# A change to a kernel

A Trainium2 kernel in Tile. Each change is traced through the code before it is run; then its result is given, and at the end why.

## The inputs

From the reference program:

~~~python
D_MODEL = 1024
BATCH = 1
SEQ = 512
DEPTH = 2
N_A = DEPTH // 2
N_B = DEPTH - N_A
N_VRES = max(N_A - 1, 0)
HEAD_DIM = 64
N_HEADS = D_MODEL // HEAD_DIM
D_FF = 4 * D_MODEL
DECAY_LORA = 64
AAA_LORA = 64
MV_LORA = 32
GATE_LORA = 160
Q_BLOCK = 128
N_MOD = 6
NORM_EPS = 1e-6
GN_EPS = 64e-5
L2_EPS = 1e-12
DEPTH_2 = 1
DN_HEADS = 8
DN_HEAD_DIM = 128
DN_WIDTH = DN_HEADS * DN_HEAD_DIM
CONV_K = 5
CHUNK = 64
MLA_HEADS = 8
Q_LORA = 512
KV_LORA = 256
NOPE_DIM = 128
ROPE_DIM = 64
V_DIM = 128
QK_DIM = NOPE_DIM + ROPE_DIM
MLA_WIDTH = MLA_HEADS * V_DIM
ROPE_THETA = 10000.0
N_EXPERTS = 16
CAPACITY_FACTOR = 2
D_EXPERT = 1024
N_BRANCHES = 2
EPS = 1e-6
IN_SPLITS = (3 * DN_WIDTH,
             DN_WIDTH,
             2 * DN_HEADS,
             2 * DN_HEADS,
             Q_LORA,
             KV_LORA,
             ROPE_DIM,
             N_BRANCHES * D_MODEL)
N_IN = sum(IN_SPLITS)
_drawn_inputs = setup_inputs
def setup_inputs(seed=0):
    out = dict(first_inputs(seed))
    for name, value in second_inputs(seed + 1).items():
        if name != "x":
            out[name + "_2"] = value
    return out
def setup_inputs(seed=0):
    import zlib
    import numpy as np
    out = dict(_drawn_inputs(seed))
    spreads = {}
    factors = {'rw_w1': 8.0,
     'rw_w2': 8.0,
     'rw_kk': 5.01,
     'rw_ka': 4.448,
     'rw_lnw': 4.926,
     'rw_lnb': 8.0,
     'kv_norm_g': 8.0,
     'kv_mod_b': 8.0,
     'kv_kg': 8.0,
     'fx_qg': 8.0,
     'final_g': 2.766,
     'b_mod_2': 3.941,
     'g_mix_2': 5.59,
     'a_log_2': 2.767,
     'dn_o_gain_2': 7.481,
     'q_gain_2': 8.0,
     'w_uq_2': 4.487,
     'kv_gain_2': 8.0,
     'g_ffn_2': 4.936}
    for name, (base, spread) in spreads.items():
        noise = np.random.default_rng([zlib.crc32(name.encode()), seed]).standard_normal(out[name].shape)
        drawn = base * np.exp(spread * noise) if base else spread * noise
        out[name] = __import__('jax').numpy.asarray(drawn.astype(out[name].dtype))
    for name, factor in factors.items():
        out[name] = (out[name] * factor).astype(out[name].dtype)
    return out
~~~

## The kernel

This version passes the check below. Parts that the changes do not touch are left out, as marked.

~~~python
import contextlib
import itertools
import numpy as _np
import concourse.bass as bass
import concourse.bacc as _bacc
import concourse.tile as _tile
from concourse import mybir
from concourse.bass_utils import run_bass_kernel_spmd as _run
F32 = mybir.dt.float32
F32R = mybir.dt.float32r
I32 = mybir.dt.int32
AF = mybir.ActivationFunctionType
OP = mybir.AluOpType
AX = mybir.AxisListType
PSUM = bass.MemoryType.PSUM
DRAM = bass.MemoryType.DRAM
D = 1024
T = 512
KT = 8
NF = 23
NS = 24
NG = 12
EPS = 1e-6
PL = 2
C1 = 3
BY = 50
BT = 150
BR = 0
CUT = (0, 4, 6, 8)
LE = (0, 3, 4, 5)
RR = 13
GA = 2
BU = 0
FP = (2,)
FQ = ()
FG = ()
G4 = 3
GC = (0, 0, 0, 0, 1, 2, 2, 0)
SK = (0, 0)
SR = (0, 0)
SP0 = (2, 2)
SP1 = (0, 0)
SC = (0, 0)
SM = (1, 1)
PIN = mybir.EngineType.DVE
SI = 16
S_T = 0
BG = 50
QB = 3
PQ = 0
NP = ()
NM = ()
MB = "f"
MA = 2
LQ = lambda nc: nc.gpsimd
LK = lambda nc: nc.vector
DM = 1
GQ = (0, 3)
AH = 3
def _consts():
    c = {}
    i = _np.arange(128)
    c["ident"] = _np.eye(128)
    c["ones"] = _np.ones((128, 128))
    s, t = (i % 64)[:, None], _np.arange(64)[None, :]
    c["gmask"] = _np.concatenate([s < t, s <= t], 1)
    s1 = _np.tile((_np.arange(512) % 64 != 0)[None], (128, 1))
    for nh in (1, 2):
        hs, sl = _np.zeros((128, 2, 32)), _np.zeros((128, 8, nh))
        for hd in range(nh):
            for a in range(2):
                for b in (0, 16):
                    hs[hd * 64:hd * 64 + 128 // nh, a, nh * a + hd + b] = 1
                    for j in range(4):
                        sl[32 * j + nh * a + hd + b, 4 * a + j, hd] = 1
        c[f"hsum{nh}"], c[f"hsel{nh}"] = hs.reshape(128, 64), sl.reshape(128, 8 * nh)
    c["part"] = _np.stack([i % 32 >= 16, _np.where(i % 32 < 16, 1, -1)], 1)
    s2 = _np.concatenate([_np.zeros((128, 384)), _np.where(i[None, :] <= i[:, None], 0.0, -1e30)], 1)
    c["bo2"] = i[:, None] // 64 == _np.arange(2)[None]
    c["modsel"] = (i[:, None] % 32 == i[None, :] % 32) * 1.0
    c["le"] = i[:, None] <= i[None, :]
    c["lt"] = i[:, None] < i[None, :]
    c["ge"] = i[:, None] >= i[None, :]
    c["gt"] = i[:, None] > i[None, :]
    c["qscale"] = _np.where(i[:, None] % 16 == 0, 128.0 ** -0.5, 1.0)
    c["invf"] = (10000.0 ** (-(i % 32) / 32.0))[:, None]
    rot = _np.zeros((128, 128))
    for m in range(128):
        rot[m + 32 if m % 64 < 32 else m - 32, m] = -1.0 if m % 64 < 32 else 1.0
    c["rot"] = rot
    c["iota64"] = _np.tile(_np.arange(1, 65)[None], (128, 1))
    vals = [1e-6, 64e-5, 4e-6]
    c["eps"] = _np.tile(_np.array(vals)[None], (128, 1))
    out, off, o = [], {}, 0
    for k, v in c.items():
        v = v.astype(_np.float32)
        out.append(v)
        off[k] = (o, v.shape[1])
        o += v.shape[1]
    masks = _np.stack([s1, s2]).astype(_np.float32)
    return _np.ascontiguousarray(_np.concatenate(out, 1)), off, masks
_COLS = [
    ("c", 8), ("c_2", 8), ("mod_b", 96), ("norm_mix_g", 16), ("norm_mlp_g", 16),
    ("rw_mu", 48), ("rw_w0", 8), ("rw_a0", 8), ("rw_kk", 8), ("rw_ka", 8), ("rw_rk", 8),
    ("rw_lnw", 8), ("rw_lnb", 8),
    ("kv_norm_g", 8), ("kv_mod_b", 16), ("final_g", 8), ("b_mod_2", 48), ("g_mix_2", 8),
    ("g_ffn_2", 8), ("conv_w_2", 120), ("g_final_2", 8), ("q_gain_2", 4), ("kv_gain_2", 2),
    ("dn_o_gain_2", 1),
]
_HEADS = [("kv_kg", 64, 2), ("fx_qg", 64, 2), ("kv_fb", 16, 1)]
def _pcols(inp):
    out, off, o = [], {}, 0
    for n, k in _COLS:
        out.append(_np.asarray(inp[n]).reshape(k, 128).T)
        off[n] = o
        o += k
    for n, k, r in _HEADS:
        v = _np.concatenate([_np.asarray(inp[n]).reshape(k)] * r)
        v = _np.concatenate([v, _np.zeros(128 - v.size, v.dtype)])
        out.append(v[:, None])
        off[n] = o
        o += 1
    return _np.ascontiguousarray(_np.concatenate(out, 1)), off
class K:
    def __init__(self, tc, nc, A, coff, poff):
        self.tc, self.nc, self.A = tc, nc, A
        self.coff, self.poff = coff, poff
        self.n = 0
        self.fs = self.fb = False
        self.hold = None
        self.nt = 0
    def nm(self, s="t"):
        self.n += 1
        return f"{s}{self.n}"
    def s(self, dt=F32, shape=None):
        if self.fs:
            return self.fp.tile([128, 512], dt, name=self.nm("f"), tag="f")
        return self.sp.tile([128, 512] if shape is None else shape, dt, name=self.nm("s"), tag="s")
    def psr(self):
        return self.bank("b")
    def ps(self):
        return self.bank("f" if self.fb else "b")
    def cst(self, name):
        o, w = self.coff[name]
        return self.C[:, o:o + w]
    def mask(self, i):
        t = self.wp.tile([128, 512], F32, name=self.nm("mask"), bufs=1)
        self.nc.sync.dma_start(t, self.A["masks"][i])
        return t
    def col(self, name, i=0, n=1):
        o = self.poff[name] + i
        return self.P[:, o:o + n]
    def open_weights(self, wel=2048):
        self.wel = wel
        self.wcm = self.tc.tile_pool(name=self.nm("wp"), bufs=2, side="right", reuse_waits="tile")
        self.wp = self.wcm.__enter__()
    def close_weights(self):
        self.wcm.__exit__(None, None, None)
    def wsplit(self, src, shape, lo_eng=None):
        nc = self.nc
        raw = self.wp.tile(shape, F32, name=self.nm("wr"), tag="wr")
        hi = self.wp.tile(shape, F32R, name=self.nm("wh"), tag="wh")
        lo = self.wp.tile(shape, F32R, name=self.nm("wl"), tag="wl")
        for sl, ap in src:
            nc.sync.dma_start(raw[:, :, sl], ap)
        nc.scalar.activation(hi, raw, AF.Copy)
        (lo_eng or nc.vector).tensor_tensor(lo, raw, hi.bitcast(F32), op=OP.subtract)
        return hi, lo
    def split(self, src, hi=None, lo=None, lo_eng=None):
        nc = self.nc
        hi = hi or self.s(F32R)
        lo = lo or self.s(F32R)
        nc.scalar.activation(hi, src, AF.Copy)
        (lo_eng or nc.vector).tensor_tensor(lo, src, hi.bitcast(F32), op=OP.subtract)
        return hi, lo
    def dense_fm(self, W, h, n0, n1, use, kt0=0):
        self.dense_cols(W, h, [[(c, min(128, n1 - c))] for c in range(n0, n1, 128)], use, kt0)
    def dense_cols(self, W, h, tiles, use, kt0=0):
# ... lines 179 to 207 left out
    def dense_tm(self, W, h, n0, n1, use):
        self.dense_tmc(W, h, [[(c, 512)] for c in range(n0, n1, 512)], use)
# ... lines 210 to 232 left out
    def headsum(self, pss, sqs, a, nh):
        for j, sq in enumerate(sqs):
            self.nc.tensor.matmul(pss[32 * j:32 * j + 32], self.cst(f"hsum{nh}")[:, a * 32:a * 32 + 32], sq,
                                  start=(a == 0), stop=(a == 1), skip_group_check=True)
# ... lines 237 to 249 left out
        def get(i):
            o = (i % 4) * 128
            pt = self.ps()
            nc.tensor.matmul(pt, sel[i // 4][:, o:o + 128], rr, start=True, stop=True)
            return pt
        return get
    def mod_setup(self):
        nc = self.nc
        self.crep = {}
        for n in ("c", "c_2"):
            ca = self.cp.tile([128, 8], F32, name=self.nm("ca"))
            nc.scalar.activation(ca, self.col(n, 0, 8), AF.Silu)
            r = self.cp.tile([128, 8, 32], F32, name=self.nm("crep"))
            nc.vector.tensor_copy(r, ca.unsqueeze(2).to_broadcast([128, 8, 32]))
            self.crep[n] = r
    def mod_gen(self, jobs):
        nc = self.nc
        steps = [(job, hb, kh, j) for job in jobs for hb in range(2) for kh in range(2) for j in (0, 2)]
        def load(i):
            (_, W, v, _, _), hb, kh, j = steps[i]
            raw = self.mq.tile([128, 2, 512], F32, name=self.nm("mr"), tag="mr", bufs=4)
            r0, c0 = kh * 512 + j * 128, v * 1024 + hb * 512
            nc.sync.dma_start(raw, W[r0:r0 + 256, c0:c0 + 512].rearrange("(k p) n -> p k n", p=128))
            return raw
        held = [load(i) for i in range(3)]
        for i, ((cn, W, v, bias, out), hb, kh, j) in enumerate(steps):
# ... lines 276 to 278 left out
            if kh + j == 0:
                pt = self.bank("m")
                if hb == 0:
                    tp = self.mq.tile([128, 32, 32], F32, name=self.nm("mt"), tag="mt", bufs=1)
# ... lines 283 to 295 left out
    def mod_vgen(self, jobs):
        nc = self.nc
        steps = [(job, hb, k) for job in jobs for hb in range(2) for k in range(0, 8, 2)]
        def load(i):
            (_, W, v, _, _), hb, k = steps[i]
            raw = self.mq.tile([128, 2, 512], F32, name=self.nm("mr"), tag="mr", bufs=4)
            c0 = v * 1024 + hb * 512
            nc.sync.dma_start(raw, W[k * 128:k * 128 + 256, c0:c0 + 512].rearrange("(k p) n -> p k n", p=128))
            return raw
        held = [load(i) for i in range(3)]
        for i, ((cn, W, v, bias, out), hb, k) in enumerate(steps):
# ... lines 307 to 309 left out
            if hb + k == 0:
                acc = self.mq.tile([128, 2, 512], F32, name=self.nm("mt"), tag="mt", bufs=1)
# ... lines 312 to 327 left out
    def norm_table(self):
        if self.nt in LE:
            self.ln_exp()
        else:
            self.tc.keep_in_program_order(self.nc.scalar.preload_act_table(AF.Ln))
        self.nt += 1
    def ln_exp(self):
        self.tc.keep_in_program_order(self.nc.scalar.preload_act_table_set("natural_log_exp_and_others"))
# ... lines 336 to 351 left out
    def rstd_fm(self, xT):
        return self.rstd_of(self.sumsq(xT))
    def rstd_of(self, pt):
        nc = self.nc
        ln = self.s()
        nc.scalar.activation(ln, pt, AF.Ln, scale=1.0 / D, bias=self.cst("eps")[:, 0:1])
        r = self.s()
        nc.scalar.activation(r, ln, AF.Exp, scale=-0.5)
        return r
# ... lines 361 to 401 left out
    def rwkv(self, x_dram, G, sh, gt, xT):
# ... lines 403 to 419 left out
        def mix(j, k):
            o = self.s()
            nc.vector.scalar_tensor_tensor(o, xx[k], self.col("rw_mu", j * 8 + k), hT[k], op0=OP.mult, op1=OP.add)
            return o
        wa = self.wp.tile([128, KT, 128], F32, name=self.nm("lw"), tag="wr")
# ... lines 425 to 435 left out
        for k in range(KT):
            if k % 4 == 0:
                wg4 = self.wp.tile([128, 4, 160], F32, name=self.nm("lw"), tag="wr")
# ... lines 439 to 447 left out
        w2 = self.wp.tile([128, D], F32, name="w2", bufs=1)
        nc.sync.dma_start(w2[0:64], A["rw_w2"])
        nc.sync.dma_start(w2[64:128], A["rw_a2"])
        def mixs(j, k, xl=True):
            lo = self.wp.tile([128, 512], F32R, name=self.nm("xl"), tag="xl", bufs=8) if xl else None
            return self.split(mix(j, k), lo=lo, lo_eng=nc.gpsimd)
        hw0 = self.mp.tile([128, 8], F32, name="hw0")
        ha0 = self.mp.tile([128, 8], F32, name="ha0")
# ... lines 456 to 471 left out
        V = [[None, None] for _ in range(4)]
        xv = [mixs(3, k) for k in range(KT)]
        xk, xr = [], []
        def use_v(cb, tt, pt):
            t = self.s()
            nc.scalar.activation(t, pt, AF.Copy)
            V[tt][cb] = self.keep(t)
            if cb == 0:
                xk.extend(mixs(2, k, False) for k in (2 * tt, 2 * tt + 1))
# ... lines 481 to 501 left out
        oka = self.mp.tile([128, 8], F32, name="oka")
        nc.vector.tensor_scalar(oka, self.col("rw_ka", 0, 8), -1.0, 1.0, op0=OP.mult, op1=OP.add)
        WCp = self.mp.tile([128, 8, 8], F32, name="WCp")
        WCh = self.mp.tile([128, 16, 8], F32, name="WCh")
        bonus = self.mp.tile([128, 4, 16], F32, name="bonus")
        spr = self.spread(rinv, 2)
        AR = [[None, None] for _ in range(8)]
        BK = [[None, None] for _ in range(8)]
        pbon = self.ps()
        held = []
        def use_r(p, pt):
            held.append((p, pt))
            if p:
                make_r(*held.pop(0))
        def make_r(p, pt):
# ... lines 517 to 521 left out
            W = self.wp.tile([128, 8, 65], F32, name=self.nm("W"), tag="w65")
# ... lines 523 to 560 left out
        Y = [[None, None] for tt in range(4)]
        with tc.tile_pool(name="rwb", bufs=2, side="right", reuse_waits="tile") as bp:
            def new_sv(c):
                out = []
                for g in range(2):
                    t = self.s()
                    nc.sync.dma_start(t[64:128], V[c // 2][g][(c % 2) * 64:(c % 2) * 64 + 64])
                    out.append(t)
                return out
            X, BKt, GB = [None, None], [None, None], [None, None]
            def prepare(hf):
                eng = nc.gpsimd if hf else nc.vector
                GBh = bp.tile([128, 32, 128], F32, name=self.nm("GB"), tag="gb")
# ... lines 574 to 622 left out
                P = bp.tile([128, 32, 32], F32, name=self.nm("P"), tag="p4", bufs=2)
                R = bp.tile([128, 32, 32], F32, name=self.nm("R"), tag="p4", bufs=2)
                tm = bp.tile([128, 256], F32, name=self.nm("tm"), tag="tm", bufs=1)
# ... lines 626 to 640 left out
                TT = bp.tile([128, 32, 32], F32, name=self.nm("TT"), tag="p4", bufs=2)
                W1 = bp.tile([128, 32, 32], F32, name=self.nm("W1"), tag="p4", bufs=2)
# ... lines 643 to 664 left out
            def finish(tt, g):
                y = Y[tt][g]
                y3 = y.rearrange("p (h v) -> p h v", v=64)
                st = self.mp.tile([128, 2, 8], F32, name=self.nm("st"), tag="st8", bufs=4)
# ... lines 669 to 680 left out
            GH = []
# ... lines 682 to 713 left out
            SV = [new_sv(0), new_sv(1)]
# ... lines 715 to 719 left out
            for c in range(8):
# ... lines 721 to 732 left out
                for g in range(2):
# ... lines 734 to 737 left out
                    z[g] = bp.tile([128, 512], F32, name=self.nm("z"), tag="z", bufs=3)
# ... lines 739 to 790 left out
        for p in range(8):
# ... lines 792 to 795 left out
            G, H = GH[p]
# ... lines 797 to 805 left out
        def use_o(m, pt):
            nc.vector.scalar_tensor_tensor(xo[m], pt, gt[:, m:m + 1], xo[m], op0=OP.mult, op1=OP.add)
# ... lines 808 to 815 left out
            def use_u(m, pt):
                r = self.s()
                nc.scalar.activation(r, pt, AF.Relu)
                sq = self.s()
                nc.gpsimd.tensor_tensor(sq, r, r, op=OP.mult)
                u.append(self.split(sq))
                self.spare(sp if q < 3 else 2 * sp)
            self.dense_fm(up, h, q * 1024, q * 1024 + 1024, use_u)
            def use_d(m, pt):
                nc.vector.scalar_tensor_tensor(xT[m], pt, gt[:, m:m + 1], xT[m], op0=OP.mult, op1=OP.add)
                self.spare(sp if q < 3 else 0)
            self.dense_fm(down, u, 0, D, use_d, kt0=q * 8)
        return xT
    def head_rms(self, pss, n=64):
        nc = self.nc
        r = self.s()
        nc.scalar.activation(r, pss, AF.Ln, scale=1.0 / n, bias=self.cst("eps")[:, 0:1])
        nc.scalar.activation(r, r, AF.Exp, scale=-0.5)
        return self.spread(r, 2)
    def attend(self, units, score, finish, ahead=2):
        held = [score(u) for u in units[:ahead]]
        for i, u in enumerate(units):
            if i + ahead < len(units):
                held.append(score(units[i + ahead]))
            finish(u, *held[i])
            held[i] = None
    def fox(self, xT, Gkv, shkv, G, sh, gt):
# ... lines 843 to 847 left out
        vpm = tc.tile_pool(name="vp", bufs=1, side="right", reuse_waits="tile")
# ... lines 849 to 855 left out
            def use(p, pt):
                o = self.s()
                nc.scalar.activation(o, pt, AF.Copy)
                sq = self.s()
                nc.scalar.activation(sq, pt, AF.Square)
                sqs.append(sq)
                if p % 4 == 3:
                    self.headsum(pss, sqs, p // 4, 2)
                    sqs.clear()
                dst.append(o)
            return use
        f = self.s()
        F = self.s()
        def use_f(m, pt):
            q = slice(0, 16)
            nc.vector.tensor_scalar(f[q], pt[q], self.col("kv_fb")[q], None, op0=OP.add)
            e = self.s()
            nc.vector.scalar_tensor_tensor(e[q], f[q], -1.0, f[q], op0=OP.mult, op1=OP.max)
            nc.scalar.activation(e[q], e[q], AF.Exp, scale=-1.0)
            nc.scalar.activation(e[q], e[q], AF.Ln, bias=1.0)
            nc.vector.scalar_tensor_tensor(f[q], f[q], 0.0, e[q], op0=OP.min, op1=OP.subtract)
            on = self.s()
            nc.vector.memset(on[q], 1.0)
            nc.vector.tensor_tensor_scan(F[q], on[q], f[q], 0.0, op0=OP.mult, op1=OP.add)
# ... lines 880 to 883 left out
        qd = self.dp.tile([16, 4, 512], F32, name="qd")
        kd = self.dp.tile([16, 4, 512], F32, name="kd")
        on = self.s()
# ... lines 887 to 896 left out
        V = [[None, None] for _ in range(4)]
        def use_v(cb, tt, pt):
            V[tt][cb] = vp.tile([128, 512], F32, name=self.nm("V"), tag="v", bufs=8)
            nc.scalar.activation(V[tt][cb], pt, AF.Copy)
# ... lines 901 to 905 left out
        qg = self.mp.tile([128, 1], F32, name="qg")
# ... lines 907 to 911 left out
        def use_g(m, pt):
            t = self.s()
            nc.scalar.activation(t, pt, AF.Tanh, scale=0.5)
            th.append(t)
# ... lines 916 to 918 left out
        qk = lambda n: vp.tile([128, 512], F32R, name=self.nm("qk"), tag=n, bufs=QB)
        def gate(p):
            with self.behind(BG, slots=False):
                self.dense_fm(wqg, h, D + p * 128, D + p * 128 + 128, use_g)
# ... lines 923 to 951 left out
        def score(u):
# ... lines 953 to 958 left out
            N = qt * 128 + 128
# ... lines 960 to 966 left out
            st = self.mp.tile([128, 4], F32, name=self.nm("st"), tag="st", bufs=8)
            L = self.s()
# ... lines 969 to 973 left out
        def finish(u, L):
# ... lines 975 to 979 left out
            N = qt * 128 + 128
# ... lines 981 to 1001 left out
        def use_o(m, pt):
            nc.vector.scalar_tensor_tensor(xT[m], pt, gt[:, m:m + 1], xT[m], op0=OP.mult, op1=OP.add)
# ... lines 1004 to 1011 left out
    def spill(self, xT):
        d = self.dp.tile([D, 512], F32, name=self.nm("xd"))
        for k in range(KT):
            self.nc.sync.dma_start(d[k * 128:k * 128 + 128], xT[k])
        return d
    def keep(self, t, dt=F32):
        d = self.dp.tile([128, 512], dt, name=self.nm("kd"))
        self.nc.scalar.dma_start(d, t)
        return d
    def fetch(self, d, dt=F32, q=slice(0, 128)):
        t = self.s(dt)
        self.nc.sync.dma_start(t[q], d[q])
        return t
    @contextlib.contextmanager
    def behind(self, by=1000000, slots=True):
        tc = self.tc
        p, fs, fb = tc.cur_priority, self.fs, self.fb
        tc.cur_priority = p + by
        self.fs, self.fb = slots, True
        yield
        self.fs, self.fb = fs, fb
        tc.cur_priority = p
    def run(self, gen):
        for _ in gen:
            pass
    def dense_gen(self, chunks, ps, los):
        nc = self.nc
        def prepare(i):
            W, kt0, nk, tiles = chunks[i][:4]
            runs, o = [], 0
            for t in tiles:
                for c, w in t:
                    if runs and runs[-1][1] + runs[-1][2] == c:
                        runs[-1][2] += w
                    else:
                        runs.append([o, c, w])
                    o += w
            return self.wsplit([(slice(a, a + w), W[kt0 * 128:(kt0 + nk) * 128, c:c + w].rearrange("(k p) n -> p k n", p=128))
                                for a, c, w in runs], [128, nk, o], los[i % len(los)])
        nxt = prepare(0)
        for i, (W, kt0, nk, tiles, h, use, tm) in enumerate(chunks):
# ... lines 1053 to 1075 left out
    def fm_chunks(self, W, cols, h, use, nk=8, kt0=0, per=1):
        out = []
        for i in range(0, len(cols), per):
            out.append((W, kt0, nk, cols[i:i + per], h, (lambda b: lambda j, pt: use(b + j, pt))(i), False))
        return out
    def dn_gates(self, pt):
        nc, A = self.nc, self.A
        rep = self.mp.tile([128, 2, 16], F32, name="rep", bufs=1)
        nc.sync.dma_start(rep[:, 0], A["a_log_2"].to_broadcast([128, 16]))
        nc.sync.dma_start(rep[:, 1], A["dt_bias_2"].to_broadcast([128, 16]))
        T = lambda n: self.mp.tile([128, 4, 16], F32, name=n, bufs=1)
# ... lines 1087 to 1119 left out
        EG, EL, ET = res
# ... lines 1121 to 1125 left out
    def tri_inverse2(self, bp, UB):
        nc = self.nc
        P = bp.tile([128, 32, 32], F32, name=self.nm("P"), tag="p4", bufs=2)
        R = bp.tile([128, 32, 32], F32, name=self.nm("R"), tag="p4", bufs=2)
        tm = bp.tile([128, 256], F32, name=self.nm("tm"), tag="tm", bufs=1)
        Q = [slice(32 * d, 32 * d + 32) for d in range(4)]
# ... lines 1132 to 1150 left out
        T1 = bp.tile([128, 32, 32], F32, name=self.nm("T1"), tag="p4", bufs=2)
# ... lines 1152 to 1155 left out
        W1 = bp.tile([128, 32, 32], F32, name=self.nm("W1"), tag="p4", bufs=2)
# ... lines 1157 to 1173 left out
        H = [slice(0, 64), slice(64, 128)]
        T2 = bp.tile([128, 16, 64], F32, name=self.nm("T2"), tag="p4", bufs=2)
        W2 = bp.tile([128, 16, 64], F32, name=self.nm("W2"), tag="p4", bufs=2)
# ... lines 1177 to 1200 left out
    def dn_cols(self, gi):
        return [part * 8 + 4 * gi + i for part in range(3) for i in range(4)]
    def dn_conv(self, m, pt):
        nc = self.nc
        cw = lambda j: self.col("conv_w_2", j * 24 + m)
        y = self.s()
        nc.scalar.activation(y, pt, AF.Identity, scale=cw(2))
        for j, (o, n) in ((0, (2, 0)), (1, (1, 0)), (3, (0, 1)), (4, (0, 2))):
            w = 512 - abs(j - 2)
            nc.vector.scalar_tensor_tensor(y[:, o:o + w], pt[:, n:n + w], cw(j), y[:, o:o + w], op0=OP.mult, op1=OP.add)
        th = self.s()
        nc.scalar.activation(th, y, AF.Tanh, scale=0.5)
        nc.vector.scalar_tensor_tensor(y, th, 1.0, y, op0=OP.add, op1=OP.mult)
        return y
    def dn_group(self, bp, tiles, gi, gs, Zs, out):
# ... lines 1216 to 1247 left out
        UB = bp.tile([128, 32, 128], F32, name=self.nm("UB"), tag="ub", bufs=1)
        IN = [[None] * 4, [None] * 4]
# ... lines 1250 to 1252 left out
        for i in range(4):
# ... lines 1254 to 1259 left out
            for d in range(2):
# ... lines 1261 to 1268 left out
                E = self.s()
# ... lines 1270 to 1277 left out
            for d in range(2):
                dh = d * 8 + 4 * gi + i
                E = Es[d]
# ... lines 1281 to 1284 left out
                IN[d][i] = bp.tile([128, 512], F32, name=self.nm("in"), tag="in", bufs=8)
                nc.vector.tensor_tensor(IN[d][i], pq, E, op=OP.mult)
            yield 1.5
        yield from self.tri_inverse2(bp, UB)
        S = [None, None]
        O = [None] * 4
        hsl = csl
        b4 = lambda t, c, d: t[:, c, d * 8 + 4 * gi:d * 8 + 4 * gi + 4].unsqueeze(2).to_broadcast([128, 4, 128])
        col = lambda t, c, d, i: t[:, c, d * 8 + 4 * gi + i:d * 8 + 4 * gi + i + 1]
        for st in range(4):
            cc = (st, 3 - st)
            Z, pz = [None, None], [None, None]
            if st > 0:
                pk, pq = [self.ps(), self.ps()], [None, None]
                for d in range(2):
                    for i in range(4):
                        nc.tensor.matmul(pk[d][:, hsl[i]], kT[i][:, csl[cc[d]]], S[d][:, hsl[i]], start=(i == 0), stop=True, skip_group_check=True)
                    Z[d] = self.s()
                    for i in range(4):
                        nc.vector.scalar_tensor_tensor(Z[d][:, hsl[i]], pk[d][:, hsl[i]], col(gs["nEG"], cc[d], d, i), V[i][:, csl[cc[d]]], op0=OP.mult, op1=OP.add)
                for d in range(2):
                    c = cc[d]
                    pq = self.ps()
                    for i in range(4):
                        nc.tensor.matmul(pq[:, hsl[i]], qT[i][:, csl[c]], S[d][:, hsl[i]], start=(i == 0), stop=True, skip_group_check=True)
                    if O[c] is None:
                        O[c] = self.s()
                        for i in range(4):
                            nc.scalar.activation(O[c][:, hsl[i]], pq[:, hsl[i]], AF.Copy, scale=col(gs["EG"], c, d, i))
                    else:
                        for i in range(4):
                            nc.vector.scalar_tensor_tensor(O[c][:, hsl[i]], pq[:, hsl[i]], col(gs["EG"], c, d, i), O[c][:, hsl[i]], op0=OP.mult, op1=OP.add)
                yield 1.5
            VN, VS = [None, None], [None, None]
            for d in range(2):
                c = cc[d]
                pz = self.ps()
                for i in range(4):
                    nc.tensor.matmul(pz[:, hsl[i]], UB[:, d * 16 + i * 4 + c, :], V[i][:, csl[c]] if st == 0 else Z[d][:, hsl[i]],
                                     start=(i == 0), stop=True, skip_group_check=True)
                if st < 3:
                    VS[d] = self.s()
                    nc.vector.tensor_tensor(v3(VS[d]), v3(pz), b4(gs["BL"], c, d), op=OP.mult)
                VN[d] = self.s()
                for i in range(4):
                    nc.scalar.activation(VN[d][:, hsl[i]], pz[:, hsl[i]], AF.Copy, scale=col(gs["B"], c, d, i))
            yield 1.5
            if st < 3:
                for d in range(2):
                    c = cc[d]
                    pn = self.ps()
                    for i in range(4):
                        nc.tensor.matmul(pn[:, hsl[i]], KTk[i][:, csl[c]], VS[d][:, hsl[i]], start=(i == 0), stop=True, skip_group_check=True)
                    Sn = self.s()
                    if st == 0:
                        nc.vector.tensor_copy(Sn, pn)
                    else:
                        for i in range(4):
                            nc.vector.scalar_tensor_tensor(Sn[:, hsl[i]], S[d][:, hsl[i]], col(gs["ET"], c, d, i), pn[:, hsl[i]], op0=OP.mult, op1=OP.add)
                    S[d] = Sn
            for d in range(2):
                c = cc[d]
                po = self.ps()
                for i in range(4):
                    nc.tensor.matmul(po[:, hsl[i]], IN[d][i][:, csl[c]], VN[d][:, hsl[i]], start=(i == 0), stop=True, skip_group_check=True)
                if O[c] is None:
                    O[c] = self.s()
                    nc.scalar.activation(O[c], po, AF.Copy)
                else:
                    nc.vector.tensor_tensor(O[c], po, O[c], op=OP.add)
            yield 1.5
        st = self.mp.tile([128, 4, 4], F32, name=self.nm("so"), tag="so", bufs=2)
        rs = self.mp.tile([128, 4, 4], F32, name=self.nm("so"), tag="so", bufs=2)
        for tt in range(4):
            sq = self.s()
            nc.scalar.activation(sq, O[tt], AF.Square)
            nc.vector.tensor_reduce(st[:, tt], v3(sq), axis=AX.X, op=OP.add)
        self.ln_exp()
        nc.scalar.activation(rs, st, AF.Ln, scale=1.0 / 128, bias=self.cst("eps")[:, 0:1])
        nc.scalar.activation(rs, rs, AF.Exp, scale=-0.5)
        hg = self.mp.tile([128, 1], F32, name="hg", bufs=1)
        nc.vector.tensor_scalar(hg, self.col("dn_o_gain_2"), 0.5, None, op0=OP.mult)
        for tt in range(4):
            nc.gpsimd.tensor_tensor(v3(O[tt]), v3(O[tt]), rs[:, tt, :].unsqueeze(2).to_broadcast([128, 4, 128]), op=OP.mult)
        yield 7.0
        for i in range(4):
            zz = self.fetch(Zs[4 * gi + i])
            po = self.ps()
            for tt in range(4):
                nc.tensor.transpose(po[:, tt * 128:tt * 128 + 128], O[tt][:, hsl[i]], idn)
            y = self.s()
            nc.vector.scalar_tensor_tensor(y, po, hg, zz, op0=OP.mult, op1=OP.mult)
            out.append(self.keep(y))
            yield 0.4
    def mixer(self, H, bpm):
        nc, tc, A = self.nc, self.tc, self.A
        self.close_slots()
        self.open_slots(NS)
        bp = bpm.__enter__()
        gpm = tc.tile_pool(name="gp", bufs=NG, side="right", reuse_waits="tile")
        self.gp = gpm.__enter__()
        W = A["w_in_2"]
        gs = {}
        tA = []
        self.run(self.dense_gen(self.fm_chunks(W, [[(m * 128, 128)] for m in self.dn_cols(0)], lambda: H[0],
                                               lambda i, pt: tA.append(self.dn_conv(self.dn_cols(0)[i], pt)))
                                + self.fm_chunks(W, [[(4096, 32)]], lambda: H[0], lambda i, pt: gs.update(self.dn_gates(pt))),
                                self.ps, (nc.vector, nc.gpsimd)))
        tB, Zs, Gt, yd, ym = [], [], [], [], []
        def use_b(i, pt):
            tB.append(self.keep(self.dn_conv(self.dn_cols(1)[i], pt)))
        def use_z(i, pt):
            t = self.s()
            nc.scalar.activation(t, pt, AF.Tanh, scale=0.5)
            nc.vector.scalar_tensor_tensor(t, t, 1.0, pt, op0=OP.add, op1=OP.mult)
            Zs.append(self.keep(t))
        def use_g(i, pt):
            t = self.s()
            nc.scalar.activation(t, pt, AF.Tanh, scale=0.5)
            Gt.append(self.keep(t))
        tl = lambda lo, n: [[(lo + i * 128, 128)] for i in range(n)]
        hf = lambda: H[0]
        cks = self.fm_chunks(W, [[(m * 128, 128)] for m in self.dn_cols(1)], hf, use_b)
        cks += self.fm_chunks(W, tl(3072, 8), hf, use_z)
        cks += self.fm_chunks(W, tl(4960, 16), hf, use_g)
        with self.behind():
            self.run(self.mla_gen(cks, H, ym))
        self.run(self.dn_group(bp, lambda: tA, 0, gs, Zs, yd))
        self.run(self.dn_group(bp, lambda: [self.fetch(t) for t in tB], 1, gs, Zs, yd))
        gpm.__exit__(None, None, None)
        bpm.__exit__(None, None, None)
        self.close_slots()
        self.close_psum()
        self.open_psum(b=8)
        self.open_slots(42)
        merged = []
        def ld(ys, new):
            return [self.split(self.fetch(a), new(), new(), nc.gpsimd) for a in ys]
        def use_o(first):
            def use(m, pt):
                t = self.fetch(Gt[m if first else 8 + m])
                if first:
                    nc.vector.scalar_tensor_tensor(t, t, 1.0, pt, op0=OP.add, op1=OP.mult)
                    merged.append(t)
                else:
                    nc.vector.scalar_tensor_tensor(t, t, 1.0, pt, op0=OP.add, op1=OP.mult)
                    nc.gpsimd.tensor_tensor(merged[m], merged[m], t, op=OP.add)
            return use
        y1 = ld(yd, lambda: self.s(F32R))
        y2 = ld(ym, lambda: self.fp.tile([128, 512], F32R, name=self.nm("f"), tag="f"))
        self.run(self.dense_gen(self.fm_chunks(A["w_o_dn_2"], tl(0, 8), y1, use_o(True))
                                + self.fm_chunks(A["w_o_mla_2"], tl(0, 8), y2, use_o(False)), self.ps, (nc.vector, nc.gpsimd)))
        return merged
    def rope_tables(self):
        nc = self.nc
        pi = self.s(I32)
        nc.sync.dma_start(pi, self.A["pos"].to_broadcast([128, 512]))
        ang, k, r = self.s(), self.s(), self.s()
        nc.vector.tensor_copy(ang, pi)
        nc.vector.tensor_scalar(ang, ang, self.cst("invf")[:, 0:1], None, op0=OP.mult)
        big = 12582912.0
        nc.vector.tensor_scalar(k, ang, float(1 / (2 * _np.pi)), big, op0=OP.mult, op1=OP.add)
        nc.vector.tensor_scalar(k, k, -big, None, op0=OP.add)
        two_pi = 2 * _np.pi
        c1 = 6.28125
        c2 = float(_np.float32(_np.round((two_pi - c1) * 2 ** 21) / 2 ** 21))
        c3 = float(_np.float32(two_pi - c1 - c2))
        nc.vector.scalar_tensor_tensor(r, k, -c1, ang, op0=OP.mult, op1=OP.add)
        nc.vector.scalar_tensor_tensor(r, k, -c2, r, op0=OP.mult, op1=OP.add)
        nc.vector.scalar_tensor_tensor(r, k, -c3, r, op0=OP.mult, op1=OP.add)
        lim = float(_np.nextafter(_np.float32(_np.pi), _np.float32(0)))
        nc.vector.tensor_scalar(r, r, lim, -lim, op0=OP.min, op1=OP.max)
        sn, cs = self.s(), self.s()
        nc.scalar.activation(sn, r, AF.Sin)
        nc.vector.scalar_tensor_tensor(r, r, -1.0, r, op0=OP.mult, op1=OP.max)
        nc.vector.tensor_scalar(r, r, -1.0, float(_np.float32(_np.pi / 2)), op0=OP.mult, op1=OP.add)
        nc.scalar.activation(cs, r, AF.Sin)
        return cs, sn
    def rope(self, x, cs, sn, rows=128):
        nc = self.nc
        q = slice(0, rows)
        pr = self.ps()
        nc.tensor.matmul(pr[q], self.cst("rot")[q, q], x[q], start=True, stop=True)
        t = self.s()
        nc.vector.tensor_tensor(t[q], pr[q], sn[q], op=OP.mult)
        nc.gpsimd.tensor_tensor(x[q], x[q], cs[q], op=OP.mult)
        nc.gpsimd.tensor_tensor(x[q], x[q], t[q], op=OP.add)
    def mla_gen(self, cks, H, out):
        nc, A = self.nc, self.A
        raw, nq, nk = [], [], []
        kr, tb, acc = [None], [None], [None]
        new = lambda dt=F32: self.gp.tile([128, 512], dt, name=self.nm("g"), tag="g")
        def use_c(m, pt):
            if m == 2:
                kr[0] = self.s()
                nc.scalar.activation(kr[0][0:64], pt[0:64], AF.Copy)
                return
            i, n, dst, gain = (m, 2, nk, "kv_gain_2") if m < 2 else (m - 3, 4, nq, "q_gain_2")
            t = new() if m < 2 else self.s()
            nc.scalar.activation(t, pt, AF.Copy)
            sq = self.s()
            nc.scalar.activation(sq, pt, AF.Square)
            if i == 0:
                acc[0] = self.bank("m")
                raw.clear()
            nc.tensor.matmul(acc[0], self.cst("ones"), sq, start=(i == 0), stop=(i == n - 1))
            raw.append(t)
            if i == n - 1:
                r = self.s()
                self.ln_exp()
                nc.scalar.activation(r, acc[0], AF.Ln, scale=1.0 / (128 * n), bias=self.cst("eps")[:, 0:1])
                nc.scalar.activation(r, r, AF.Exp, scale=-0.5)
                for j, x in enumerate(raw):
                    nc.vector.scalar_tensor_tensor(x, x, self.col(gain, j), r, op0=OP.mult, op1=OP.mult)
                    dst.append(self.split(x, new(F32R), new(F32R), nc.gpsimd))
                raw.clear()
        QS = 192 ** -0.5
        Qd, Kt, V = [None] * 12, [], [[None] * 4 for _ in range(2)]
        turn = []
        def flush():
            for i, t in turn:
                self.rope(t, *tb[0])
                Qd[i] = self.keep(t)
            turn.clear()
        def use_q(i, pt):
            if i == 0:
                H[0] = None
                tb[0] = self.rope_tables()
                self.rope(kr[0], *tb[0], 64)
                nc.scalar.activation(kr[0][64:128], kr[0][0:64], AF.Copy)
                kr[0] = self.split(kr[0])
            t = self.s()
            nc.scalar.activation(t, pt, AF.Copy, scale=QS)
            flush()
            if i >= 8:
                turn.append((i, t))
            else:
                Qd[i] = self.keep(t)
        def use_k(i, pt):
            flush()
            t = self.s()
            nc.vector.tensor_copy(t, pt)
            Kt.append(t)
        def use_v(g):
            def use(tt, pt):
                V[g][tt] = new()
                nc.scalar.activation(V[g][tt], pt, AF.Copy)
            return use
        W, wu, wk = A["w_in_2"], A["w_uq_2"], A["w_ukv_2"]
        h = lambda: H[0]
        lat = self.fm_chunks(W, [[(c, min(128, 4960 - c))] for c in (4640, 4768, 4896, 4128, 4256, 4384, 4512)], h, use_c)
        cks = cks[:-8] + lat + cks[-8:]
        qt = [[(i * 192, 128)] for i in range(8)] + [[(p * 384 + 128, 64), (p * 384 + 320, 64)] for p in range(4)]
        cks += self.fm_chunks(wu, qt, lambda: nq, use_q, nk=4, per=2)
        cks += self.fm_chunks(wk, [[(i * 256, 128)] for i in range(8)], lambda: nk, use_k, nk=2, per=4)
        cks += [(wk, 0, 2, [[((4 * g + i) * 256 + 128, 128) for i in range(4)]], lambda: nk, use_v(g), True) for g in range(2)]
        yield from self.dense_gen(cks, self.ps, (nc.gpsimd, nc.vector))
        del nq[:], nk[:]
        tb[0] = None
        idn = self.cst("ident")
        QK, QR = {}, {}
        def load(h):
            if h < 8:
                if h % 2 == 0:
                    QR[h // 2] = self.fetch(Qd[8 + h // 2])
                r = QR[h // 2]
                a = self.s(F32R)
                q = [slice(0, 64), slice(64, 128)][::1 - 2 * (h % 2)]
                nc.scalar.activation(a[q[0]], r[q[0]], AF.Copy)
                nc.gpsimd.tensor_tensor(a[q[1]], r[q[0]], a[q[0]].bitcast(F32), op=OP.subtract)
                QK[h] = self.split(self.fetch(Qd[h]), lo_eng=LQ(nc)) + (a, q[0]) + self.split(Kt[h], lo_eng=LK(nc))
                Kt[h] = None
        def score(u):
# ... lines 1558 to 1570 left out
            st = self.mp.tile([128, 4], F32, name=self.nm("st"), tag="st", bufs=8)
            nc.vector.tensor_reduce(st[:, 0:1], pS, axis=AX.X, op=OP.max, negate=True)
            L = self.s()
# ... lines 1574 to 1605 left out
        held = [score(u) for u in units[:MA]]
# ... lines 1607 to 1613 left out
    def route(self, xT, G, sh, meanwhile):
        nc, A = self.nc, self.A
        idn = self.cst("ident")
        wr = self.mp.tile([128, KT, 16], F32, name="wr16", bufs=1)
        wg = self.mp.tile([128, KT, 32], F32, name="wr32", bufs=1)
        w1 = self.mp.tile([128, 32], F32, name="w1", bufs=1)
        ws = self.mp.tile([128, KT, 16], F32, name="ws", bufs=1)
        cb = self.mp.tile([128, 2, 16], F32, name="cb", bufs=1)
        bc = lambda g: g.unsqueeze(2).to_broadcast([128, KT, 16])
        with self.behind(BR, slots=False):
# ... lines 1624 to 1648 left out
        rs = self.mp.tile([128, 4], F32, name="rs", bufs=1)
# ... lines 1650 to 1653 left out
        aff = self.mp.tile([128, 4, 16], F32, name="aff", bufs=1)
        st = self.mp.tile([128, 4, 2], F32, name="rst", bufs=1)
# ... lines 1656 to 1670 left out
        m8 = self.mp.tile([16, 8], F32, name="m8", bufs=1)
# ... lines 1672 to 1675 left out
        on = self.s()
# ... lines 1677 to 1683 left out
        pos = self.mp.tile([128, 4, 16], F32, name="pos", bufs=1)
        nc.vector.tensor_copy(pos, pp[:, 0:64].rearrange("p (t e) -> p t e", e=16))
        return aff, pos
    def experts(self, ring, xT, gain, sh, gt):
# ... lines 1688 to 1705 left out
        XE, OH = [[None] * 8 for _ in range(2)], [[None] * 4 for _ in range(2)]
        OT = [None] * 8
        def hots(g):
            for tt in range(4):
                OH[g][tt] = self.s(F32R)
                nc.vector.tensor_tensor(OH[g][tt].rearrange("p (e s) -> p e s", s=64),
                                        pos[:, tt, 8 * g:8 * g + 8].unsqueeze(2).to_broadcast([128, 8, 64]),
                                        iot.unsqueeze(1).to_broadcast([128, 8, 64]), op=OP.is_equal)
        def gather(g, fs):
            for f in fs:
                pt = self.ps()
                for tt in range(4):
                    hi, lo = ht[tt][f // 4]
                    fs = slice((f % 4) * 128, (f % 4) * 128 + 128)
                    nc.tensor.matmul(pt, hi[:, fs], OH[g][tt], start=(tt == 0), stop=False)
                    nc.tensor.matmul(pt, lo[:, fs], OH[g][tt], start=False, stop=(tt == 3))
                XE[g][f] = self.s()
                nc.scalar.activation(XE[g][f], pt, AF.Identity, scale=gain[:, f:f + 1], bias=sh[:, f:f + 1])
        gate = self.mp.tile([128, 8], F32, name="gate", bufs=1)
        def load(W, e, k0):
            w = ring()
            nc.sync.dma_start(w, W[e, k0 * 128:k0 * 128 + 256].rearrange("(k p) n -> p k n", p=128))
            return w
# ... lines 1729 to 1746 left out
        for pr in range(8):
            g, co = pr // 4, (pr % 4) * 128
            G = [self.ps() for _ in range(2)]
            U = [self.ps() for _ in range(2)]
# ... lines 1751 to 1767 left out
            HT = []
# ... lines 1769 to 1779 left out
            def down(pt, w, k):
                for i in range(len(w[0])):
                    for e in range(2):
                        q = slice(64 * e, 64 * e + 64)
                        o = ((k + i) % 4) * 128 + 64 * e
                        n = w[e][i].shape[-1]
                        last = nc.tensor.matmul(pt[q, :n], HT[(k + i) // 4][:, o:o + 64], w[e][i], start=(k + i == 0), stop=(k + i == 7),
                                                skip_group_check=True)
                return last
            def add(py, ms):
                n = 128 * len(ms)
                hi, lo = self.s(F32R), self.s(F32R)
                nc.scalar.activation(hi[:, :n], py[:, :n], AF.Copy, scale=gate[:, pr:pr + 1])
                nc.vector.scalar_tensor_tensor(lo[:, :n], py[:, :n], gate[:, pr:pr + 1], hi[:, :n].bitcast(F32), op0=OP.mult, op1=OP.subtract)
                for j, m in enumerate(ms):
                    js = slice(j * 128, j * 128 + 128)
                    pt = self.ps()
                    nc.tensor.matmul(pt, hi[:, js], OT[pr], start=True, stop=False)
                    nc.tensor.matmul(pt, lo[:, js], OT[pr], start=False, stop=True)
                    nc.vector.scalar_tensor_tensor(xT[m], pt, gt[:, m:m + 1], xT[m], op0=OP.mult, op1=OP.add)
            def square(m, add_to=None):
                sq = self.s()
                nc.scalar.activation(sq, xT[m], AF.Square)
                if add_to is not None:
                    nc.vector.tensor_tensor(sq, sq, add_to, op=OP.add)
                return sq
            W = A["w_down_2"]
# ... lines 1807 to 1843 left out
    def begin(self, st, slots=66):
        tc, nc = self.tc, self.nc
        self.cp = st.enter_context(tc.tile_pool(name="cp", bufs=1))
        nC = sum(w for _, w in self.coff.values())
        self.C = self.cp.tile([128, nC], F32, name="C")
        nc.scalar.dma_start(self.C, self.A["C"])
        nP = sum(n for _, n in _COLS) + len(_HEADS)
        self.P = self.cp.tile([128, nP], F32, name="P")
        nc.scalar.dma_start(self.P, self.A["P"])
        self.mp = st.enter_context(tc.tile_pool(name="mp", bufs=2))
        self.dp = st.enter_context(tc.tile_pool(name="dp", bufs=1, space=DRAM))
        self.open_psum(b=5, f=2, m=1)
        self.open_mq()
        self.open_slots(slots)
    def open_mq(self):
        self.mqm = self.tc.tile_pool(name=self.nm("mq"), bufs=1, side="right", reuse_waits="tile")
        self.mq = self.mqm.__enter__()
    def open_psum(self, **bufs):
        self.pb = bufs
        self.ppm = self.tc.tile_pool(name=self.nm("pp"), bufs=1, space=PSUM, reuse_waits="tile")
        self.pp = self.ppm.__enter__()
    def close_psum(self):
        self.ppm.__exit__(None, None, None)
    def bank(self, tag):
        return self.pp.tile([128, 512], F32, name=self.nm("ps" + tag), tag=tag, bufs=self.pb[tag])
    def open_slots(self, slots):
        self.scm = self.tc.tile_pool(name=self.nm("sp"), bufs=slots, reuse_waits="tile")
        self.sp = self.scm.__enter__()
    def close_slots(self):
        self.scm.__exit__(None, None, None)
    def gain(self, g, sc):
        t = self.cp.tile([128, 8], F32, name=self.nm("gain"))
        self.nc.vector.scalar_tensor_tensor(t, sc, 1.0, g, op0=OP.add, op1=OP.mult)
        return t
    def affine(self, v, a, b):
        t = self.cp.tile([128, 8], F32, name=self.nm("aff"))
        self.nc.vector.tensor_scalar(t, v, a, b, op0=OP.mult, op1=OP.add)
        return t
    def mods(self, cn, W, b, vs, M):
        return [(cn, W, v, self.col(b[0], b[1] + v * 8, 8), M[:, v]) for v in vs]
    def spare(self, n):
        traced = self.nc.cur_bb.bb.instructions
        eng = mybir.EngineType.PE if self.done < 32 else PIN
        last = next(i for i in reversed(traced) if i.engine == eng)
        with self.behind(BY, slots=False), self.tc.issue_after(last):
            for _ in range(n):
                self.done += 1
                next(self.rest, None)
    def need(self, n):
        self.spare(max(0, 8 * n - self.done))
    def program(self, out):
        tc, nc, A, col = self.tc, self.nc, self.A, self.col
        with contextlib.ExitStack() as st:
            self.begin(st, 59)
            self.mod_setup()
            M0, M1, M2 = (self.cp.tile([128, 6, 8], F32, name=n) for n in ("M0", "M1", "M2"))
            MK = self.cp.tile([128, 2, 8], F32, name="MK")
# ... lines 1901 to 1903 left out
            G = self.gain(col("norm_mix_g", 0, 8), M0[:, 1])
# ... lines 1905 to 1911 left out
            G = self.gain(col("norm_mlp_g", 0, 8), M0[:, 4])
# ... lines 1913 to 1915 left out
            G = self.gain(col("norm_mix_g", 8, 8), M1[:, 1])
            xT = self.fox(xT, Gk, MK[:, 0], G, M1[:, 0], self.affine(M1[:, 2], 1.0, 1.0))
            G = self.gain(col("norm_mlp_g", 8, 8), M1[:, 4])
# ... lines 1919 to 1924 left out
            fpm = tc.tile_pool(name="fp", bufs=NF, side="right", reuse_waits="tile")
            self.fp = fpm.__enter__()
            self.open_weights(1024)
            bpm = tc.tile_pool(name="dnp", bufs=1, side="right", reuse_waits="tile")
            G = self.gain(col("g_mix_2", 0, 8), M2[:, 1])
            nc.vector.tensor_tensor(G, G, col("final_g", 0, 8), op=OP.mult)
            r1, r2 = self.rstd_twice(xT, col("final_g", 0, 8))
            new = lambda: self.fp.tile([128, 512], F32R, name=self.nm("f"), tag="f")
# ... lines 1933 to 1937 left out
            H = [h]
# ... lines 1939 to 1943 left out
            def use_o(m, pt):
                nc.vector.scalar_tensor_tensor(xT[m], pt, gt[:, m:m + 1], xT[m], op0=OP.mult, op1=OP.add)
# ... lines 1946 to 1949 left out
            ringm = tc.tile_pool(name="ring", bufs=RR, side="right", reuse_waits="tile")
            rg = ringm.__enter__()
            ring = lambda: rg.tile([128, 2, 1024], F32, name=self.nm("rg"), tag="rg")
            G = self.gain(col("g_ffn_2", 0, 8), M2[:, 4])
# ... lines 1954 to 1960 left out
    def load_x(self, ap):
        out = []
        for k in range(KT):
            x = self.s()
            self.nc.sync.dma_start(x, ap[k * 128:k * 128 + 128])
            out.append(x)
        return out
_DEV = [
# ... lines 1969 to 1974 left out
def kernel(**inputs):
# ... lines 1976 to 1985 left out
    for n, a in arrays.items():
        nm = f"in_{n}_dram"
        A[n] = nc.dram_tensor(nm, a.shape, mybir.dt.from_np(a.dtype), kind="ExternalInput").ap()
        feed[nm] = a
    out = nc.dram_tensor("out_0_dram", (D, T), F32, kind="ExternalOutput").ap()
# ... lines 1991 to 1996 left out
~~~

## The check

Each version is built for the chip and then run in the instruction-level simulator with its race detector on. The run must end, and the outputs must be finite and agree with the reference within bounds. A version can fail by a data race, a semaphore race, a deadlock, NaN or inf, wrong values, a read of memory that it has not written, or a refusal by the build. The simulator fills memory that was never written with NaN and refuses most reads of bytes that still belong to an earlier tile. Tile gives a tile its slot at its first write; tiles of one tag take their slots in the order in which the code first writes them, while other ready work may be reordered; a deadlock over slots is found when the kernel is built. The race detector takes semaphore waits and drains, with what follows from them, as order. Queue order serves between TensorE's matmuls and transposes, except in the row-tile case below; on another engine it does not order a compute instruction's write after an earlier compute instruction's read, whatever the distance. It also counts as data races, when nothing orders them, two engines on one PSUM bank and 32-partition quadrant, reads included; two matmuls from different row tiles of one tiling mode into one bank and quadrant; and two Pool instructions in which different Q7 cores both read or both write the same 16 partitions, the cores being counted from each operand's start partition. A wait on an engine's compute instruction covers its earlier compute instructions. Most reads of SBUF or PSUM bytes last written under another tensor's name are refused, padding included.

## Change 1, to the kernel above

~~~diff
--- before.py
+++ after.py
@@ -28,7 +28,7 @@
 BR = 0
 CUT = (0, 4, 6, 8)
 LE = (0, 3, 4, 5)
-RR = 13
+RR = 14
 GA = 2
 BU = 0
 FP = (2,)
@@ -1416,7 +1416,7 @@
         self.close_slots()
         self.close_psum()
         self.open_psum(b=8)
-        self.open_slots(42)
+        self.open_slots(38)
         merged = []
         def ld(ys, new):
             return [self.split(self.fetch(a), new(), new(), nc.gpsimd) for a in ys]
~~~

### Trace

1. Hunk 1: `RR = 13` becomes `RR = 14`. It sets `bufs` of the pool "ring", tag "rg", tiles `[128, 2, 1024]` F32, 8192 bytes per partition each.
Hunk 2: `self.open_slots(42)` becomes `self.open_slots(38)` in `mixer`. It touches pool `sp`, tag "s", `[128, 512]`, 2048 bytes each. No shape, index, bank or semaphore is named.

2. Space. The ring goes from 13 × 8192 = 106496 to 114688 bytes, plus 8192. The slots go from 42 × 2048 = 86016 to 77824, minus 8192. If both pools are live together the sum stays 192512 bytes. The Trainium skill's SBUF page gives about 208 KiB usable per partition, so some 20 KiB remains for `cp`, `mp` and the rest, as before. No printed line closes these slots between `mixer` and the ring; lines 1946-1949 and 1954-1960 are left out. On the printed lines the total is unchanged.

3. Ring depth. `ring = lambda: rg.tile(...)` rotates tiles by tag. A 14th buffer only allows one more weight load ahead; each load is `nc.sync.dma_start(w, ...)` into a fresh tile, which Tile orders. Can more buffers starve anything? They hold weights and not slots, so this place closes.

4. Slots in the end of `mixer`. `y1` takes hi and lo for 8 inputs: 16 slots. `y2` takes hi and lo from `fp`: 16 of 23, no slots. Each `self.fetch(a)` is a temporary slot, freed after `split`. `merged` grows to 8. First trip m = 0: 16 + 1; m = 7: 16 + 8. In the second half `t` is one extra at a time. The maximum needed is near 25 to 27, below 38. Does `xT` add 8? Even then 35 is under 38. This use closes.

5. Slots in `experts`, where the same pool serves. `xT` is updated by `nc.vector.scalar_tensor_tensor(xT[m], pt, gt[:, m:m + 1], xT[m], ...)` for every pair: 8 slots held throughout. `hi, lo = ht[tt][f // 4]` names 4 token tiles × 2 halves × 2 = 16 tiles of 512 columns. Could these sit in `fp`? 23 × 2048 = 47104 bytes beside the ring would make 239616 bytes, over 208 KiB, so they belong to slots. They are needed until `gather(1, ...)` ends. `XE[g][f] = self.s()` is 8 per group, and group 0 is needed by pairs 0 to 3. `OH[g][tt] = self.s(F32R)` is 4 per group.

6. Count at pair 0. `xT` 8, `ht` 16, `XE[0]` 8: 32. While `OH[0]` lives for later pairs, plus `OT[0]`: 32 + 4 + 1 = 37. If all four `OT` are made first and `OH[0]` is freed, it is 32 + 4 = 36. On top come `HT`, indexed `HT[(k + i) // 4]`, 2 tiles: 39 or 38, before any temporary of the gate product. Then `add` takes `hi, lo = self.s(F32R), self.s(F32R)`: again 39 or 38 after `HT` is freed. With 42 slots either count leaves 3 or 4 free; with 38 it leaves less than none or none.

7. Middle and last trips. When group 1 arrives, `ht` still lives: `xT` 8 + `ht` 16 + `OH[1]` 4 + 8 of `XE` for group 0 + `OT` 3 if all four were made at pair 0 = 39, again above 38. At pair 7, `ht` and `XE[0]` are dead: 8 + 8 + 4 + a few, well below. The exact placement of hots and gathers is in left-out lines 1729-1767, so the count may fall by one or two.

8. What follows from a shortage? A tile gets its slot at first write, in code order within the tag. `hi` would wait for a slot whose release needs a later reader: `ht` waits for the gathers of group 1, `XE[0]` for pairs 1 to 3, `xT` for the end. These come after `hi` in code order and themselves need new slots. That is a cycle found at build. No byte is overwritten, since a tile waits for release, so no race or stale read arises.

9. Weighing. Space and the merge phase close. The peak in `experts`, about 38 to 40 against 38, is the fault met first, at the build. What keeps it from certainty is the hidden placement in `experts`. Forecast: a deadlock over slots.

Verdict before the run: it deadlocks (chance of passing: 27 in 100).

### Result

The version deadlocked.

~~~text
DeadlockException: Deadlock detected!
Tile s3869_19612 (needed by I-19613, InstTensorTensor from kernel.py::1773) is waiting for a slot of tag 's' of pool 'sp3578' (bufs=38); all of that tag's slots are held by s3723_18878, s3724_18880, s3725_18882, s3726_18884, s3727_18886, s3728_18888, s3729_18890, s3730_18892, s3781_19242, s3782_19243, s3785_19253, s3786_19254, s3789_19264, s3790_19265, s3793_19275, s3794_19276, s3797_19286, s3798_19287, s3801_19297, s3802_19298, s3805_19308, s3806_19309, s3809_19319, s3810_19320, s3820_19373, s3822_19384, s3828_19399, s3830_19410, s3834_19433, s3836_19444, s3840_19467, s3842_19478, s3857_19562 [cut]
Tile rg3904_19751 (needed by I-19752, InstDMACopy from kernel.py::1727) is waiting for a slot of tag 'rg' of pool 'ring' (bufs=14); all of that tag's slots are held by rg3874_19623, rg3875_19625, rg3876_19635, rg3877_19637, rg3878_19647, rg3879_19649, rg3880_19659, rg3881_19661, rg3898_19715, rg3899_19717, rg3900_19727, rg3901_19729, rg3902_19739, rg3903_19741.
If the tiles on a line above must be live at the same time, raise bufs= for their tag or give some of them another tag.
  line 1991, in kernel: with _tile.TileContext(nc) as tc:
~~~

## Trying a fix

Step 6 found it: in the visible part of the cut list, the sixteen `ht` tiles s3781 to s3810 and likely `XE` tiles s3820 to s3842 help fill `bufs=38`, so s3869 starves. One more slot is supplied; sharing dead tiles' space pays its 2048 bytes and keeps `RR = 14`.

~~~diff
--- before.py
+++ after.py
@@ -260,5 +260,5 @@
             ca = self.cp.tile([128, 8], F32, name=self.nm("ca"))
             nc.scalar.activation(ca, self.col(n, 0, 8), AF.Silu)
-            r = self.cp.tile([128, 8, 32], F32, name=self.nm("crep"))
+            r = self.cp.tile([128, 8, 32], F32, name=self.nm("crep"), tag="crep", bufs=2)
             nc.vector.tensor_copy(r, ca.unsqueeze(2).to_broadcast([128, 8, 32]))
             self.crep[n] = r
@@ -503,5 +503,5 @@
         nc.vector.tensor_scalar(oka, self.col("rw_ka", 0, 8), -1.0, 1.0, op0=OP.mult, op1=OP.add)
         WCp = self.mp.tile([128, 8, 8], F32, name="WCp")
-        WCh = self.mp.tile([128, 16, 8], F32, name="WCh")
+        WCh = self.mp.tile([128, 16, 8], F32, name="WCh", tag="WCh", bufs=2)
         bonus = self.mp.tile([128, 4, 16], F32, name="bonus")
         spr = self.spread(rinv, 2)
@@ -1417,5 +1417,5 @@
         self.close_psum()
         self.open_psum(b=8)
-        self.open_slots(38)
+        self.open_slots(39)
         merged = []
         def ld(ys, new):
@@ -1615,8 +1615,8 @@
         nc, A = self.nc, self.A
         idn = self.cst("ident")
-        wr = self.mp.tile([128, KT, 16], F32, name="wr16", bufs=1)
-        wg = self.mp.tile([128, KT, 32], F32, name="wr32", bufs=1)
+        wr = self.mp.tile([128, KT, 16], F32, name="wr16", tag="WCh", bufs=2)
+        wg = self.cp.tile([128, KT, 32], F32, name="wr32", tag="crep", bufs=2)
         w1 = self.mp.tile([128, 32], F32, name="w1", bufs=1)
-        ws = self.mp.tile([128, KT, 16], F32, name="ws", bufs=1)
+        ws = self.mp.tile([128, KT, 16], F32, name="ws", tag="WCh", bufs=2)
         cb = self.mp.tile([128, 2, 16], F32, name="cb", bufs=1)
         bc = lambda g: g.unsqueeze(2).to_broadcast([128, KT, 16])
~~~

One slot lets s3869 be written, after which its transposes likely release the temporaries that later tiles wait for. Space stays even: the slot adds 2048 bytes, while `wr16` and `ws` give up 512 each and `wr32` 1024 by reusing tiles dead by `route`. The main risk is a later peak in the left-out lines of `experts`, likely around the second group, that needs a fortieth slot. Chance of passing: 64 in 100.

The patched version passed the check.

The pass confirms that 39 slots suffice with `RR = 14` and the tag sharing; the patched version was not run on a chip. It cures the deadlock and gives up a quarter of the slot saving, while `wr16`, `wr32` and `ws` now share slots with `WCh` and the `crep` tiles. Not all of that space need come from dead tiles: the pool `mp` has `bufs=2`, so a second `WCh` slot may have stood idle before. No run shows that those sharing hunks were needed, as `open_slots(39)` was not tried alone. The readings of `XE` and of the transposes guess at left-out lines.

## Why change 1 failed

The rule is the check's: a tile gets its slot at its first write, and tiles of one tag are first written in code order, so a tile whose turn has come cannot be passed over while every holder waits for a later reader. Before the change 42 slots covered the peak in `experts`. The run with 39 passes, so the shortage that stopped the build was of a single slot.

The ring line is likely a consequence: all 14 ring holders carry instruction ids above 19613, so they are weights for work behind the stuck tile. `RR = 14` itself is not at fault, since the patched version keeps it.

On a chip. The build stops while the instructions are being ordered, so no program exists and nothing reaches a chip.

The trace in hindsight. Step 6 decided it: 39 or 38 tiles before any temporary of the gate product, against 38. The printed ids ascend and none lies between `s3810` and `s3820`, where `OH[0]`, which the first `gather` reads, would be expected. So the count of 37 with `OH[0]` still live likely does not apply, and the other one, 36, fits better. Whether the two tiles beyond it are `HT` or temporaries of the gate product cannot be read from the cut list.

Step 8 is false where it says "`hi` would wait": the message names an InstTensorTensor in the lines after `HT = []`, while `hi` is written by `nc.scalar.activation` in `add`, which is met later. The cycle it describes is otherwise of the right kind.

The byte sums of steps 2 and 5 recount correctly. The lifetimes in steps 6 to 8 rested on left-out placement of `hots` and `gather`. The runs settle that 38 slots are too few, and that 39 are enough in the patched version.

To carry over. When a `bufs` count shrinks for a pool reused by a later phase, add up the tiles of that tag live at the later phase's peak, including hi and lo pairs and whatever is held until a later reader, rather than checking only the phase beside the edited line.
